# A change to a kernel

A Trainium2 kernel in Tile. Each change is traced through the code before it is run; then its result is given, and at the end why.

## The inputs

From the reference program:

~~~python
D_MODEL = 1024
BATCH = 1
SEQ = 1024
DEPTH = 1
GLA_HEADS = 4
GLA_DK = 64
GLA_DV = 128
GLA_RANK = 16
GLA_TAU = 16.0
GLA_CHUNK = 64
SGU_GROUPS = 4
SGU_DC = 128
SGU_CHUNK = 128
D_FF = 4 * D_MODEL
EPS = 1e-6
GLA_QK = GLA_HEADS * GLA_DK
GLA_V = GLA_HEADS * GLA_DV
SGU_W = SGU_GROUPS * SGU_DC
D_MIX = GLA_V + SGU_W
IN_SIZES = (GLA_QK, GLA_QK, GLA_V, GLA_V, GLA_RANK, GLA_RANK, SGU_W, SGU_W)
D_IN = GLA_QK * 2 + GLA_V * 2 + GLA_RANK * 2 + SGU_W * 2
SPLIT_POINTS = (GLA_QK, 2 * GLA_QK, 2 * GLA_QK + GLA_V, 2 * GLA_QK + 2 * GLA_V,
                2 * GLA_QK + 2 * GLA_V + GLA_RANK, 2 * GLA_QK + 2 * GLA_V + 2 * GLA_RANK,
                2 * GLA_QK + 2 * GLA_V + 2 * GLA_RANK + SGU_W)
_first_inputs = first_inputs
_narrow_inputs = first_inputs
D_MIX_2 = 2 * D_MODEL
D_SSM = D_MIX_2 // 2
SSM_HEAD_DIM = 64
SSM_HEADS = D_SSM // SSM_HEAD_DIM
SSM_GROUPS = 2
SSM_HEADS_PER_GROUP = SSM_HEADS // SSM_GROUPS
D_STATE = 128
D_CONV = 5
CHUNK = 128
def setup_inputs(seed=0):
    out = dict(first_inputs(seed))
    for name, value in second_inputs(seed + 1).items():
        if name != "x":
            out[name + "_2"] = value
    for name, value in third_inputs(seed + 2).items():
        if name != "x":
            out[name + "_3"] = value
    return out
def setup_inputs(seed=0):
    import zlib
    import numpy as np
    out = dict(_drawn_inputs(seed))
    spreads = {}
    factors = {}
    for name, (base, spread) in spreads.items():
        noise = np.random.default_rng([zlib.crc32(name.encode()), seed]).standard_normal(out[name].shape)
        drawn = base * np.exp(spread * noise) if base else spread * noise
        out[name] = __import__('jax').numpy.asarray(drawn.astype(out[name].dtype))
    for name, factor in factors.items():
        out[name] = (out[name] * factor).astype(out[name].dtype)
    return out
~~~

## The kernel

This version passes the check below. Parts that the changes do not touch are left out, as marked.

~~~python
import math
from contextlib import ExitStack
import numpy as np
import concourse.bass as bass
import concourse.tile as tile
from concourse import mybir
from concourse._compat import with_exitstack
from concourse.masks import make_identity
F32 = mybir.dt.float32
F32R = mybir.dt.float32r
BF16 = mybir.dt.bfloat16
U8 = mybir.dt.uint8
I32 = mybir.dt.int32
AF = mybir.ActivationFunctionType
OP = mybir.AluOpType
AX = mybir.AxisListType
PSUM = bass.MemoryType.PSUM
DRAM = bass.MemoryType.DRAM
S = 1024
NT = 8
ROW_BUFS = 34
LOW = 2000
A = 3
MAN = ('PE', 'DVE', 'Activation', 'Pool')
PCOLS = {}
# ... lines 26 to 34 left out
NPCOL = _n
class Kern:
    def __init__(self, ctx, tc, a):
# ... lines 38 to 41 left out
        self.cst = e(tc.tile_pool(name="cst", bufs=1))
        self.big = e(tc.tile_pool(name="big", bufs=2))
        self.rows = e(tc.tile_pool(name="rows", bufs=ROW_BUFS))
        self.sm = e(tc.tile_pool(name="sm", bufs=2))
        self.ps = e(tc.tile_pool(name="ps", bufs=2, space=PSUM))
        self.dr = e(tc.tile_pool(name="dr", bufs=1, space=DRAM))
        c = self.cst
        self.pv = c.tile([128, NPCOL], F32, name="pv")
        self.ident = c.tile([128, 128], F32, name="ident")
        make_identity(nc, self.ident)
    def consts(self):
        self.nc.sync.dma_start(self.pv, self.a["params"])
    def row(self, dt=F32, name="r", shape=(128, 1024)):
        return self.rows.tile(list(shape), dt, name=name, tag="row")
    def mm(self, shape=(128, 1024)):
        return self.ps.tile(list(shape), F32, name="mm", tag="mm")
    def tp(self, shape=(128, 4, 128)):
        return self.ps.tile(list(shape), F32, name="tp", tag="tp")
    def ax(self, shape=(128, 4, 128)):
        return self.ps.tile(list(shape), F32, name="ax", tag="ax")
    def small(self, shape, name, dt=F32, bufs=2):
        return self.sm.tile(list(shape), dt, name=name, tag=name, bufs=bufs)
    def p(self, name, i=0, n=1):
        o, w = PCOLS[name]
        return self.pv[:, o + i:o + i + n]
    def dram(self, name, shape, dt=F32):
        return self.dr.tile(list(shape), dt, name=name, tag=name)
    def bcast_row(self, name, n, off=0, dst=None):
        src = self.a[name]
        if dst is None:
            dst = self.row(name="bc_" + name)[:, :n]
        self.nc.sync.dma_start(dst, bass.AP(tensor=src.tensor, offset=src.offset + off, ap=[[0, 128], [1, n]]))
        return dst
    def weights(self, src, shape):
        nc = self.nc
        low = nc.gpsimd if self.pool_low else nc.vector
        raw = self.big.tile([128, 2048], F32, name="wraw", tag="wraw")
        nc.sync.dma_start(raw, src)
        hi = self.big.tile([128, 2048], F32R, name="whi", tag="whi")
        lo = self.big.tile([128, 2048], F32R, name="wlo", tag="wlo")
        for s in (slice(0, 1024), slice(1024, 2048)):
            nc.scalar.copy(hi[:, s], raw[:, s])
            low.tensor_sub(lo[:, s], raw[:, s], hi[:, s].bitcast(F32))
        v = lambda t: t.rearrange("p (k c) -> p k c", k=shape[0])
        return v(hi), v(lo)
    def mm3(self, out, lhs, rhs, first=True, last=True):
        t = self.nc.tensor
        t.matmul(out, lhs[0], rhs[0], start=first, stop=False)
        t.matmul(out, lhs[0], rhs[1], start=False, stop=False)
        t.matmul(out, lhs[1], rhs[0], start=False, stop=last)
    def proj_t(self, w, j, hT, m=128):
        out = self.mm((m, 1024))
        nk = len(hT)
        for h in range(2):
            for k in range(nk):
                s = slice(h * 512, h * 512 + 512)
                c = slice(j * m, j * m + m)
                self.mm3(out[:, s], (w[0][:, k, c], w[1][:, k, c]), (hT[k][0][:, s], hT[k][1][:, s]),
                         k == 0, k == nk - 1)
        return out
    def proj_t2(self, w, hT, mid=None):
        out = [self.mm(), self.mm()]
        for h in range(2):
            if h and mid:
                mid()
            s = slice(h * 512, h * 512 + 512)
            for j in range(2):
                c = slice(j * 128, j * 128 + 128)
                for k in range(8):
                    self.mm3(out[j][:, s], (w[0][:, k, c], w[1][:, k, c]), (hT[k][0][:, s], hT[k][1][:, s]), k == 0, k == 7)
        return out
    def proj_n(self, w, hT, toks, n, out=None):
        if out is None:
            out = self.mm((128, len(toks), n))
        nk = len(hT)
        for i, t in enumerate(toks):
            s = slice(t * 128, t * 128 + 128)
            for k in range(nk):
                self.mm3(out[:, i], (hT[k][0][:, s], hT[k][1][:, s]), (w[0][:, k], w[1][:, k]),
                         k == 0, k == nk - 1)
        return out
    def split(self, src, name="h", pool=False):
        hi, lo = self.row(F32R, name + "h"), self.row(F32R, name + "l")
        self.nc.scalar.copy(hi, src)
        (self.nc.gpsimd if pool else self.nc.vector).tensor_sub(lo, src, hi.bitcast(F32))
        return hi, lo
    def rsqrt(self, ssq, shape, scale, eps, name="rs"):
# ... lines 129 to 143 left out
    def rms_rows(self, X, t0, eps, out=None, n=2):
        rs = self.rms_stats(X, t0, eps, n)
        for i in range(n):
            self.nc.vector.tensor_scalar((out or X)[t0 + i], X[t0 + i], rs[:, i:i + 1], None, op0=OP.mult)
    def rms_stats(self, X, t0, eps, n=2):
        ssq = self.small([128, n], f"ssq{n}r", bufs=4)
        for i in range(n):
            self.nc.scalar.activation(self.sm.tile([128, 1024], BF16, name="junk", tag="cb"), X[t0 + i], AF.Square, accum_out=ssq[:, i:i + 1])
        return self.rsqrt(ssq, [128, n], 1.0 / 1024, eps, f"rs{n}r")
    def ln_stats(self, X, t0, eps, sums):
        m = self.small([128, 2], "lnm", bufs=4)
        self.nc.vector.tensor_scalar(m, sums, -1.0 / 1024, None, op0=OP.mult)
        ssq = self.small([128, 2], "ssq2r", bufs=4)
        for i in range(2):
            self.nc.scalar.activation(self.sm.tile([128, 1024], BF16, name="junk", tag="cb"), X[t0 + i], AF.Square, bias=m[:, i:i + 1], accum_out=ssq[:, i:i + 1])
        return m, self.rsqrt(ssq, [128, 2], 1.0 / 1024, eps, "rs2r")
    def new_hT(self):
        return [(self.row(F32R, "hTh"), self.row(F32R, "hTl")) for _ in range(8)]
    def turn(self, hT, half, xn, g, b=None):
        nc = self.nc
        xn = xn[half * 4:half * 4 + 4]
        for k in range(8):
            p = self.tp()
            for i in range(4):
                nc.tensor.transpose(p[:, i], xn[i][:, k * 128:k * 128 + 128], self.ident)
            s = slice(half * 512, half * 512 + 512)
            hi, lo = hT[k][0][:, s], hT[k][1][:, s]
            pf = p.rearrange("p a b -> p (a b)")
            gc = self.p(g, k)
            if b is None:
                nc.scalar.activation(hi, pf, AF.Copy, scale=gc)
                nc.vector.scalar_tensor_tensor(lo, pf, gc, hi.bitcast(F32), op0=OP.mult, op1=OP.subtract)
            else:
                f = self.row(name="lnf", shape=(128, 512))
                nc.scalar.activation(f, pf, AF.Identity, bias=self.p(b, k), scale=gc)
                nc.scalar.copy(hi, f)
                nc.vector.tensor_sub(lo, f, hi.bitcast(F32))
    def load_rows(self, src, ts=range(8)):
        X = []
        for t in ts:
            r = self.row(name="X")
            self.nc.sync.dma_start(r, src[t * 128:t * 128 + 128])
            X.append(r)
        return X
    def out_add(self, X, mixT, wname, g0, banks=False):
        for c in range(2):
            w = self.weights(self.a[wname][g0, c], (4, 512))
            for t0 in range(0, 8, 2):
                if banks:
                    for t in (t0, t0 + 1):
                        p = (self.ax if t % 2 else self.tp)((128, 1, 512))
                        self.proj_n(w, mixT, (t,), 512, p)
                        x = X[t][:, c * 512:c * 512 + 512]
                        self.nc.vector.tensor_add(x, p[:, 0], x)
                    continue
                p = self.proj_n(w, mixT, (t0, t0 + 1), 512)
                for i in range(2):
                    x = X[t0 + i][:, c * 512:c * 512 + 512]
                    self.nc.vector.tensor_add(x, p[:, i], x)
    def out_last(self, X, mixT, wname, done, pre, sums=None):
        w = [self.weights(self.a[wname + "_l"][i], (2, 1024)) for i in range(2)]
        for ts, ks in ((range(4), range(4)), (range(4, 8), range(2)), (range(4, 8), range(2, 4))):
            for t in ts:
                p = self.mm()
                for c in range(2):
                    s = slice(c * 512, c * 512 + 512)
                    for k in ks:
                        m = mixT[k]
                        tc = slice(t * 128, t * 128 + 128)
                        self.mm3(p[:, s], (m[0][:, tc], m[1][:, tc]), (w[k // 2][0][:, k % 2, s], w[k // 2][1][:, k % 2, s]),
                                 k == ks[0], k == ks[-1])
                if ks[-1] == 3 and sums is not None:
                    self.nc.vector.scalar_tensor_tensor(X[t], p, 0.0, X[t], op0=OP.add, op1=OP.add, accum_out=sums[:, t:t + 1])
                else:
                    self.nc.vector.tensor_add(X[t], p, X[t])
                if ks[-1] == 3:
                    done(t)
            if ks[-1] == 1:
                self.first = pre()
    def mix_load(self, d, k0):
        out = []
        for k in range(4):
            r = self.row(name="mixr")
            self.nc.sync.dma_start(r, d[k0 + k])
            out.append(r)
        return out
    def mix_rows(self, d, k0):
        return [self.split(r, "mx") for r in self.mix_load(d, k0)]
    def gate2(self, p, out):
        t = self.row(name="gt")
        self.nc.scalar.activation(t, p, AF.Tanh, scale=0.5)
        self.nc.vector.scalar_tensor_tensor(out, t, 1.0, p, op0=OP.add, op1=OP.mult)
def block(f):
    def g(K, X):
        with K.tc.tile_pool(name=f.__name__, bufs=1) as K.blk:
            return f(K, X)
    return g
@block
def block1(K, X):
    nc, a = K.nc, K.a
    hT = K.new_hT()
    mixd = K.dram("mixd1", [8, 128, 1024])
    gated = K.dram("gated1", [4, 128, 1024])
    kd, qd = K.dram("kd1", [4, 64, 1024]), K.dram("qd1", [4, 64, 1024])
    vd = K.dram("vd1", [4, 128, 8, 128])
    X, wv = [], []
# ... lines 250 to 264 left out
    waf = K.blk.tile([128, 8, 32], F32, name="waf")
    nc.sync.dma_start(waf, a["w_a1"])
    wah, wal = (K.blk.tile([128, 8, 32], F32R, name=n) for n in ("wah", "wal"))
# ... lines 268 to 270 left out
    aT = K.blk.tile([32, 1024], F32, name="aT")
    nc.scalar.copy(aT, p)
    w2 = K.blk.tile([32, 4, 128], F32, name="w2a")
# ... lines 274 to 276 left out
    scm = K.blk.tile([128, 1024], BF16, name="scm")
# ... lines 278 to 282 left out
    nc.gpsimd.iota(jp, pattern=[[1, 128]], base=0, channel_multiplier=-1, allow_small_or_imprecise_dtypes=True)
    mk = K.blk.tile([128, 2, 128], U8, name="mk1")
# ... lines 285 to 290 left out
    for dst, gi, sc in ((kd, 6, 1.0), (qd, 7, 0.125)):
        w = K.weights(a["w_in1"][gi], (8, 256))
        for j in range(2):
            p = K.proj_t(w, j, hT)
            r = K.row(name="kq")
            nc.scalar.activation(r, p, AF.Copy, scale=sc)
            nc.sync.dma_start(dst[2 * j:2 * j + 2].rearrange("h d t -> (h d) t"), r)
    v3 = lambda t: t.rearrange("p (n c) -> p n c", c=64)
    def decays(h):
        e, m = K.row(name="le"), K.row(name="lm")
        for s in range(2):
            sl = slice(s * 512, s * 512 + 512)
            p = K.ax((128, 512))
            nc.tensor.matmul(p, w2[:, h], aT[:, sl], start=True, stop=True)
            nc.scalar.activation(e[:, sl], p, AF.Abs, bias=K.p("ba", h))
            nc.vector.tensor_scalar(m[:, sl], p, K.p("ba", h), 0.0, op0=OP.add, op1=OP.min)
        nc.scalar.activation(e, e, AF.Exp, scale=-1.0)
        nc.scalar.activation(e, e, AF.Ln, bias=1.0)
        nc.vector.tensor_sub(m, m, e)
        c = K.row(name="cum")
        nc.vector.tensor_tensor_scan(c[0:64], scm[0:64], m[0:64], 0.0, op0=OP.mult, op1=OP.add)
        nc.vector.tensor_tensor_scan(c[64:128, ::-1], scm[64:128, ::-1], m[64:128, ::-1], 0.0, op0=OP.mult, op1=OP.add)
        return c
    def gla(h, c):
        kk, qq, V = K.row(name="kk"), K.row(name="qq"), K.row(name="V", shape=(128, 8, 128))
        for u in range(2):
            nc.sync.dma_start(kk[64 * u:64 * u + 64], kd[h])
            nc.sync.dma_start(qq[64 * u:64 * u + 64], qd[h])
        nc.sync.dma_start(V, vd[h])
        c3 = v3(c)
        cm, cl, dec = (K.small([128, 16], n) for n in ("cm", "cl", "dec"))
        nc.vector.tensor_copy(cm[0:64], c3[0:64, :, 32])
        nc.vector.tensor_copy(cm[64:128], c3[64:128, :, 31])
        nc.vector.tensor_copy(cl[0:64], c3[0:64, :, 63])
        nc.vector.tensor_copy(cl[64:128], c3[64:128, :, 0])
        nc.scalar.activation(dec, cl, AF.Exp, scale=1.0 / 16)
        qi, ki, kl = (K.row(name=n) for n in ("qi", "ki", "kl"))
        nc.vector.tensor_tensor(v3(kl), c3, cl[:, :, None].to_broadcast([128, 16, 64]), op=OP.subtract)
        nc.scalar.activation(kl, kl, AF.Exp, scale=-1.0 / 16)
        nc.vector.tensor_mul(kl, kl, kk)
        nc.vector.tensor_tensor(v3(qi), c3, cm[:, :, None].to_broadcast([128, 16, 64]), op=OP.subtract)
        nc.scalar.activation(ki, qi, AF.Exp, scale=-1.0 / 16)
        nc.vector.tensor_mul(ki, ki, kk)
        nc.scalar.activation(qi, qi, AF.Exp, scale=1.0 / 16)
        nc.vector.tensor_mul(qi, qi, qq)
        nc.scalar.activation(c, c, AF.Exp, scale=1.0 / 16)
        nc.gpsimd.tensor_mul(c, c, qq)
        qb = c
        kn = K.row(name="kn", shape=(128, 8, 128))
        for half in range(2):
            p = K.tp()
            for i in range(4):
                t = half * 4 + i
                nc.tensor.transpose(p[:, i], kl[:, t * 128:t * 128 + 128], K.ident)
            nc.scalar.copy(kn[:, half * 4:half * 4 + 4], p)
        kv = [K.row(name="kv", shape=(128, 8, 128)) for _ in range(2)]
        for q in range(2):
            for u in range(2):
                p = K.ax()
                pr = slice(64 * u, 64 * u + 64)
                for i in range(4):
                    t = q * 4 + i
                    nc.tensor.matmul(p[:, i], kn[pr, t], V[pr, t], start=True, stop=True)
                nc.scalar.copy(kv[q][:, u::2], p)
        AT = K.row(name="AT", shape=(128, 8, 128))
        nc.gpsimd.memset(AT, 0.0)
        for half in range(2):
            for dr in range(2):
                p = K.ax()
                for i in range(4):
                    s = slice((half * 4 + i) * 128, (half * 4 + i) * 128 + 128)
                    pr = slice(64 * dr, 64 * dr + 64)
                    nc.tensor.matmul(p[:, i], ki[pr, s], qi[pr, s], start=True, stop=True)
                nc.vector.copy_predicated(AT[:, half * 4:half * 4 + 4], mk[:, dr:dr + 1].to_broadcast([128, 4, 128]), p)
        Si = [K.row(name="Si", shape=(128, 8, 128)) for _ in range(2)]
        at = lambda L, n: L[n // 8][:, n % 8]
        nc.gpsimd.memset(at(Si, 0)[0:64], 0.0)
        nc.gpsimd.memset(at(Si, 15)[64:128], 0.0)
# ... lines 369 to 389 left out
        return on
    def gla_out(h, on):
        gt = K.row(name="gl")
        nc.sync.dma_start(gt, gated[h])
        for half in range(2):
            p = K.tp()
            for i in range(4):
                nc.tensor.transpose(p[:, i], on[:, half * 4 + i], K.ident)
            s = slice(half * 512, half * 512 + 512)
            nc.vector.scalar_tensor_tensor(gt[:, s], p.rearrange("p a b -> p (a b)"), hg[:, h:h + 1], gt[:, s], op0=OP.mult, op1=OP.mult)
        return gt
    def gates(g):
        w = K.weights(a["w_in1"][4 + g], (8, 256))
        for j in range(2):
            p = K.proj_t(w, j, hT)
            r = K.row(name="g1")
            K.gate2(p, r)
            nc.sync.dma_start(gated[2 * g + j], r)
    wsT = K.blk.tile([128, 4, 128], F32, name="wsT")
    nc.sync.dma_start(wsT, a["wsT"])
    bsB = K.blk.tile([128, 4, 128], F32, name="bsB")
    K.bcast_row("bs", 512, dst=bsB.rearrange("p a b -> p (a b)"))
    sv = [K.row(name="sv", shape=(128, 2, 512)) for _ in range(4)]
    def sgu_v(g):
        w = K.weights(a["w_in1"][g], (8, 256))
        for q in range(2):
            p = K.proj_n(w, hT, range(q * 4, q * 4 + 4), 256)
            for i in range(2):
                nc.scalar.activation(sv[q * 2 + i][:, :, g * 256:g * 256 + 256], p[:, 2 * i:2 * i + 2], AF.Gelu)
    def sgu_norm():
        for r in range(4):
            f = sv[r].rearrange("p a (g c) -> p (a g) c", g=4)
            sq = K.row(name="svsq", shape=(128, 8, 128))
            nc.gpsimd.tensor_mul(sq, f, f)
            ssq = K.small([128, 8], "ssq8")
            nc.vector.tensor_reduce(ssq, sq, axis=AX.X, op=OP.add)
            rs = K.rsqrt(ssq, [128, 8], 1.0 / 128, 1e-6, "rs8")
            nc.vector.tensor_tensor(f, f, rs[:, :, None].to_broadcast([128, 8, 128]), op=OP.mult)
    def sgu(n):
        w = K.weights(a["w_in1"][2 + n], (8, 256))
        for j in range(2):
            g = 2 * n + j
            p = K.proj_t(w, j, hT)
            su = K.row(name="su")
            nc.scalar.activation(su, p, AF.Gelu)
            mx = K.row(name="sgu")
            for h in range(2):
                p = K.ax()
                for i in range(4):
                    t = h * 4 + i
                    nc.tensor.matmul(p[:, i], sv[t // 2][:, t % 2, g * 128:g * 128 + 128], wsT[:, g], start=True, stop=True)
                o = mx[:, h * 512:h * 512 + 512]
                nc.vector.scalar_tensor_tensor(o.rearrange("p (a b) -> p a b", a=4), p, K.p("sgug", g),
                                               bsB[:, g:g + 1].to_broadcast([128, 4, 128]), op0=OP.mult, op1=OP.add)
            nc.gpsimd.tensor_mul(mx, mx, su)
            nc.sync.dma_start(mixd[4 + g], mx)
    C = [decays(0), decays(1)]
    gates(0)
    o = gla(0, C[0])
    sgu_v(0)
    sgu_v(1)
    sgu_norm()
    mix = [gla_out(0, o)]
    C.append(decays(2))
    o = gla(1, C[1])
    sgu(0)
    gates(1)
    mix.append(gla_out(1, o))
    C.append(decays(3))
    o = gla(2, C[2])
    sgu(1)
    mix.append(gla_out(2, o))
    o = gla(3, C[3])
    X = K.load_rows(a["x"])
    K.out_add(X, K.mix_rows(mixd, 4), "w_out1", 1)
    mix.append(gla_out(3, o))
    xn = {}
    def done(t):
        if t == 5:
            K.turn(hT, 0, [xn[i] for i in range(4)], "nmlp")
        if t % 2:
            for i in (t - 1, t):
                xn[i] = K.row(name="xn")
            K.rms_rows(X, t - 1, 1e-6, xn)
    def mlp1(u):
        return K.weights(a["w_mlp1"][u], (8, 256))
    mix = [K.split(m, "mx") for m in mix]
    del hT
    hT = K.new_hT()
    K.out_last(X, mix, "w_out1", done, lambda: mlp1(0))
    K.dbg("x_mix", X)
    del mix
    for g in range(8):
        h1 = []
        for u in range(2):
            w = mlp1(2 * g + u) if g + u else K.first
            first = K.proj_t2(w, hT, lambda: K.turn(hT, 1, [xn.pop(i, None) for i in range(8)], "nmlp")) if g + u == 0 else None
            for j in range(2):
                p = first[j] if first else K.proj_t(w, j, hT)
                r, s = K.row(name="mr"), K.row(name="ms")
                hi, lo = K.row(F32R, "m1h"), K.row(F32R, "m1l")
# ... lines 491 to 493 left out
                nc.vector.tensor_sub(lo, s, hi.bitcast(F32))
                h1.append((hi, lo))
        if g < 7:
            K.out_add(X, h1, "w_mlp2", g, banks=True)
    del hT
    return X, h1
ALPHA = 2.0 ** 0.25
LAM_INIT = 0.8 - 0.6 * math.exp(0.0)
def token_sums(K, sq, ones):
    p = K.ax((128, 8, 1))
    for t in range(8):
        K.nc.tensor.matmul(p[:, t], sq[:, t * 128:t * 128 + 128], ones[:, 0:1], start=True, stop=True)
    return p[:, :, 0]
def spread(K, f, hf):
    p = K.ax()
    for j in range(4):
        K.nc.tensor.matmul(p[:, j], f[:, hf * 4 + j:hf * 4 + j + 1].to_broadcast([128, 128]), K.ident, start=True, stop=True)
    return p.rearrange("p a b -> p (a b)")
@block
def block2(K, X):
    nc, a = K.nc, K.a
    X, h1 = X
# ... lines 516 to 520 left out
    sums = K.blk.tile([128, 8], F32, name="sums")
    hT = K.new_hT()
    def done(t):
        if t == 5:
            K.turn(hT, 0, X, "leg", "leb")
        if t % 2:
            rs = K.rms_stats(X, t - 1, 1e-6)
            for i in range(2):
                x = X[t - 1 + i]
                nc.vector.scalar_tensor_tensor(x, x, rs[:, i:i + 1], gB, op0=OP.mult, op1=OP.mult, accum_out=sums[:, t - 1 + i:t + i])
            m, rs = K.ln_stats(X, t - 1, 1e-5, sums[:, t - 1:t + 1])
            for i in range(2):
                x = X[t - 1 + i]
                nc.vector.tensor_scalar(x, x, m[:, i:i + 1], rs[:, i:i + 1], op0=OP.add, op1=OP.mult)
    K.out_last(X, h1, "w_mlp2", done, lambda: K.weights(a["w_xbc"][4], (8, 256)))
    del h1
    def second():
        K.turn(hT, 1, X, "leg", "leb")
        for t in range(8):
            nc.gpsimd.tensor_mul(X[t], X[t], gA)
            nc.gpsimd.tensor_add(X[t], X[t], bA)
            nc.sync.dma_start(hd[t], X[t])
    xd = K.dram("xd", [8, 128, 1024])
    cwh = K.blk.tile([128, 72], F32, name="cwh")
# ... lines 545 to 547 left out
    BN = [K.row(name="BN", shape=(128, 4, 2, 128)) for _ in range(2)]
# ... lines 549 to 585 left out
    sb = lambda n: K.blk.tile([128, 8, 32], F32, name=n)
    dt, acs, dec, wst, eac = sb("dt"), sb("acs"), sb("dec"), sb("wst"), sb("eac")
    waf = K.blk.tile([128, 8, 32], F32, name="waf")
    nc.sync.dma_start(waf, a["w_dt"])
    wah, wal = (K.blk.tile([128, 8, 32], F32R, name=n) for n in ("wah", "wal"))
# ... lines 591 to 598 left out
    pb = K.blk.tile([128, 32 + 32 + 16], F32, name="pb")
# ... lines 600 to 622 left out
    nc.gpsimd.iota(jp, pattern=[[1, 128]], base=0, channel_multiplier=-1, allow_small_or_imprecise_dtypes=True)
    tri = K.blk.tile([128, 2, 128], F32, name="tri")
    nc.vector.tensor_scalar(tri[:, 0], jp, 0.0, None, op0=OP.is_ge)
    nc.vector.tensor_scalar(tri[:, 1], jp, 0.0, None, op0=OP.is_le)
    ones = K.blk.tile([128, 128], F32, name="ones")
# ... lines 628 to 670 left out
    sg = K.blk.tile([128, 1], F32, name="sgl")
# ... lines 672 to 674 left out
    lam = K.blk.tile([128, 2], F32, name="lam")
# ... lines 676 to 678 left out
    nlam = K.blk.tile([128, 1], F32, name="nlam")
    nc.vector.scalar_tensor_tensor(nlam, lam[:, 1:2], -LAM_INIT, lam[:, 0:1], op0=OP.add, op1=OP.subtract)
    dist = K.blk.tile([128, 1920], mybir.dt.float16, name="dist")
    for s in range(2):
        jt = K.row(name="jt", shape=(128, 960))
        nc.gpsimd.iota(jt, pattern=[[1, 960]], base=960 * s - 896, channel_multiplier=-1, allow_small_or_imprecise_dtypes=True)
# ... lines 685 to 688 left out
    mixd = K.dram("mixd2", [16, 128, 1024])
    def z_group(g):
        w = K.weights(a["w_z"][g], (8, 256))
        for q in range(2):
            p = K.proj_n(w, hT, range(q * 4, q * 4 + 4), 256)
            r = K.row(name="z", shape=(128, 4, 256))
            K.gate2(p.rearrange("p a b -> p (a b)"), r.rearrange("p a b -> p (a b)"))
            nc.sync.dma_start(zd[q * 4:q * 4 + 4].rearrange("t p c -> p t c")[:, :, g * 256:g * 256 + 256], r)
# ... lines 697 to 726 left out
    ssg = K.blk.tile([128, 8], F32, name="ssg")
    nc.vector.tensor_scalar(ssg, K.p("ssg", 0, 8), 0.5, None, op0=OP.mult)
    def ssd_chunk(c):
# ... lines 730 to 759 left out
        for g in range(2):
            M = []
            for d in range(2):
                R = K.row(name="R", shape=(128, 8, 128))
# ... lines 764 to 798 left out
    def load_ops(h):
        out, raw, parts = [], [], []
        def loads():
            for r in range(2):
                if h:
                    t = K.big.tile([128, 2, 1024], F32, name="qk", tag="wlo")
                    f = [t[:, 0], t[:, 1]]
                else:
                    f = [K.row(name="qk") for _ in range(2)]
                for i, d in enumerate((qd, kd)):
                    for u in range(2):
                        nc.sync.dma_start(f[i][64 * u:64 * u + 64], d[h][64 * r:64 * r + 64])
                raw.append(f)
        def query(r):
            q = K.row(F32R, "Q")
            nc.scalar.copy(q, raw[r][0])
            nc.gpsimd.tensor_sub(q[64:128], raw[r][0][64:128], q[64:128].bitcast(F32))
            out.append((q,))
        def key(r):
            out[r] += K.split(raw[r][1], "K", pool=True)
        def value():
            v = K.row(name="vv", shape=(128, 8, 128))
            nc.sync.dma_start(v, vd[h])
            out.append(v)
# ... lines 823 to 833 left out
    def scores(i, r):
        h, qt = divmod(i, 8)
        q, kh, kl = ops[h][r]
        p = K.mm()
        ql = q[:, qt * 128:qt * 128 + 128]
        for s in range(2):
            ks = slice(s * 512, s * 512 + 512)
            nc.tensor.matmul(p[:, ks], ql, kh[:, ks], start=True, stop=False)
            nc.tensor.matmul(p[:, ks], ql, kl[:, ks], start=False, stop=True)
        S[i, r] = p
    def least(i, r):
        h, qt = divmod(i, 8)
        p = S.pop((i, r))
        e = K.row(name="sc")
        mn = K.small([128, 1], f"mn{r}", bufs=4)
        nc.vector.tensor_tensor_reduce(e, p, dist[:, 896 - qt * 128:1920 - qt * 128], scale=2.0 ** -(h + 1), scalar=3.0e38,
                                       op0=OP.add, op1=OP.min, accum_out=mn)
        E.setdefault(i, []).append((e, mn))
    def exps(i, r):
        h, qt = divmod(i, 8)
        e, mn = E[i][r]
        nc.scalar.activation(e, e, AF.Exp, scale=-1.0, bias=mn, accum_out=Zs[h][:, qt, r:r + 1])
    def combine(i):
        h, qt = divmod(i, 8)
        e0, e1 = (x[0] for x in E.pop(i))
        Z = K.small([128, 1], "Z", bufs=4)
# ... lines 860 to 871 left out
    def turn(i, s):
        if i % 2 == 0 and s == 0:
            wT[i // 2] = K.big.tile([128, 8, 256], F32, name="wT", tag="whi")
        p = K.tp()
        for b in range(4):
            kt = s * 4 + b
            nc.tensor.transpose(p[:, b], W[i][:, kt * 128:kt * 128 + 128], K.ident)
        if s:
            del W[i]
        nc.scalar.copy(wT[i // 2][:, s * 4:s * 4 + 4, i % 2 * 128:i % 2 * 128 + 128], p)
    def values(n, s):
        h = n // 4
        if s == 0:
            pv[n] = K.ax((128, 256))
        for kt in range(s * 4, s * 4 + 4):
            nc.tensor.matmul(pv[n], ops[h][2][:, kt], wT[n][:, kt], start=kt == 0, stop=kt == 7)
        if s:
            if n % 4 == 0:
                oT[h] = K.row(name="oT")
            nc.scalar.copy(oT[h][:, n % 4 * 256:n % 4 * 256 + 256], pv.pop(n))
            del wT[n]
# ... lines 893 to 916 left out
    W, Zs, oT, E, S, wT, pv, ends, mix = {}, {}, {}, {}, {}, {}, {}, [], []
    with K.tc.manual_schedule(engines={getattr(mybir.EngineType, e) for e in MAN}):
        scores(0, 0)
        for i in range(64 + A + 12):
            if i == 58:
                X = K.load_rows(hd.rearrange("t p c -> (t p) c"))
# ... lines 923 to 966 left out
def block3(K, X):
    nc, a = K.nc, K.a
    X, mix = X
    xd = K.dram("xd3", [8, 128, 1024])
    yd, cgd, hgd = (K.dram(n, [8, 128, 1024]) for n in ("yd3", "cgd3", "hgd3"))
    mixd = K.dram("mixd3", [8, 128, 1024])
    gB, bB = K.bcast_row("ln_g2", 1024), K.bcast_row("ln_b2", 1024)
    sums = K.blk.tile([128, 8], F32, name="sums3")
    hT = K.new_hT()
    def done(t):
        if t == 5:
            K.turn(hT, 0, X, "ln3")
        if t % 2:
            m, rs = K.ln_stats(X, t - 1, 1e-5, sums[:, t - 1:t + 1])
            for i in range(2):
                x = X[t - 1 + i]
                nc.vector.scalar_tensor_tensor(x, x, m[:, i:i + 1], gB, op0=OP.add, op1=OP.mult)
                nc.vector.scalar_tensor_tensor(x, x, rs[:, i:i + 1], bB, op0=OP.mult, op1=OP.add)
                nc.sync.dma_start(xd[t - 1 + i], x)
            K.rms_rows(X, t - 1, 1e-6)
    K.out_last(X, mix, "w_out2", done, lambda: K.weights(a["w_c"][0], (8, 256)), sums)
    del mix
    lbt = K.blk.tile([128, 4, 8], F32, name="lbt")
    l0, l1 = K.p("lb", 0, 8), K.p("lb", 8, 8)
# ... lines 991 to 996 left out
    nc.vector.tensor_mul(lbt[:, 0:2], lbt[:, 0:2], lbt[:, 2:3].to_broadcast([128, 2, 8]))
    lb, oml = lbt[:, 0], lbt[:, 1]
    ong = K.blk.tile([128, 8], F32, name="ong")
    nc.vector.tensor_scalar(ong, K.p("on", 0, 8), 0.25, None, op0=OP.mult)
    ctr = K.blk.tile([128, 128], F32, name="ctr")
    nc.vector.tensor_scalar(ctr, K.ident, 1.0 / 128, None, op0=OP.subtract)
    ones = K.blk.tile([128, 32], F32, name="ones3")
    nc.gpsimd.memset(ones, 1.0)
    lvm = K.blk.tile([128, 6, 512], U8, name="lvm")
    jx, js, jt = (K.row(name=n, shape=(128, 512)) for n in ("jx", "js", "jt"))
    for l in range(6):
        m = 1 << l
        nb = 64 // m
        nc.gpsimd.iota(jx.rearrange("p (a b c) -> p a b c", a=8, b=nb), pattern=[[0, 8], [2 * m, nb], [0, m]], base=0,
                       channel_multiplier=-1, allow_small_or_imprecise_dtypes=True)
        nc.vector.tensor_scalar(js, jx, 0.0, None, op0=OP.is_le)
        nc.vector.tensor_scalar(jt, jx, float(-m), None, op0=OP.is_gt)
        nc.vector.tensor_tensor(lvm[:, l], js, jt, op=OP.mult)
    def conv_in(j):
        w = K.weights(a["w_c"][j], (8, 256)) if j else K.first
        pv, pg = K.proj_t2(w, hT, None if j else lambda: K.turn(hT, 1, X, "ln3"))
        v = K.row(name="cv3")
        nc.scalar.activation(v, pg, AF.Sigmoid)
        nc.vector.tensor_mul(v, pv, v)
        wc = lambda i: K.p("cw3", 31 * j + i)
        y = K.row(name="cy3")
        with K.tc.high_priority(offset=-LOW):
            nc.scalar.activation(y, v, AF.Identity, scale=wc(30), bias=K.p("cb3", j))
            for i in range(30):
                o = 30 - i
                nc.vector.scalar_tensor_tensor(y[:, o:], v[:, :1024 - o], wc(i), y[:, o:], op0=OP.mult, op1=OP.add)
        return y
    def conv_out(j, y):
        sq = K.row(name="csq")
        for s in range(2):
            p = K.ax((128, 512))
            sl = slice(s * 512, s * 512 + 512)
            nc.tensor.matmul(p, ctr, y[:, sl], start=True, stop=True)
            nc.scalar.copy(y[:, sl], p)
            nc.scalar.activation(sq[:, sl], p, AF.Square)
        rs = K.rsqrt(token_sums(K, sq, ones), [128, 8], 1.0 / 128, 1e-6, "rs8")
        for hf in range(2):
            sl = slice(hf * 512, hf * 512 + 512)
            nc.vector.tensor_tensor(y[:, sl], spread(K, rs, hf), y[:, sl], op=OP.mult)
        nc.scalar.activation(y, y, AF.Identity, scale=K.p("cng", j), bias=K.p("cnb", j))
        nc.scalar.activation(sq, y, AF.Tanh, scale=0.5)
        nc.vector.scalar_tensor_tensor(y, sq, 1.0, y, op0=OP.add, op1=OP.mult)
        nc.sync.dma_start(yd[j], y)
    def gate_group(name, g, dst):
        w = K.weights(a[name][g], (8, 256))
        for j in range(2):
            p = K.proj_t(w, j, hT)
            r = K.row(name="g3")
            K.gate2(p, r)
            nc.sync.dma_start(dst[2 * g + j], r)
    def hgrn_v(g):
        w = K.weights(a["w_hi"][g], (8, 256))
        V = [K.row(name="v3", shape=(128, 4, 2, 128)) for _ in range(2)]
        for q in range(2):
            p = K.proj_n(w, hT, range(q * 4, q * 4 + 4), 256)
            nc.scalar.copy(V[q].rearrange("p a b c -> p (a b c)"), p.rearrange("p a b -> p (a b)"))
        return V
    def hgrn(h, V):
        vt = lambda t: V[t // 4][:, t % 4, h % 2]
        w = K.weights(a["w_hqf"][h], (8, 256))
        p = K.proj_t(w, 0, hT)
        q = K.row(name="q3")
        K.gate2(p, q)
        p = K.proj_t(w, 1, hT)
        F, k, G = K.row(name="F"), K.row(name="k3"), K.row(name="G")
# ... lines 1067 to 1070 left out
        AT = K.row(name="AT3", shape=(128, 8, 128))
        for half in range(2):
            p = K.ax()
            for i in range(4):
                s = slice((half * 4 + i) * 128, (half * 4 + i) * 128 + 128)
                nc.tensor.matmul(p[:, i], k[:, s], q[:, s], start=True, stop=True)
            nc.vector.tensor_tensor(AT[:, half * 4:half * 4 + 4], p, K.ident[:, None, :].to_broadcast([128, 4, 128]), op=OP.mult)
        nc.gpsimd.memset(G, 1.0)
        for l in range(6):
            m = 1 << l
            b4 = lambda t: t.rearrange("p (n u m) -> p n u m", u=2, m=m)
            Qx = K.row(name="Qx", shape=(128, 512))
            Q3 = Qx.rearrange("p (n m) -> p n m", m=m)
# ... lines 1084 to 1107 left out
        for qq in range(2):
# ... lines 1109 to 1119 left out
        for half in range(2):
            p = K.ax()
            for i in range(4):
                t = half * 4 + i
                nc.tensor.matmul(p[:, i], AT[:, t], vt(t), start=True, stop=False, skip_group_check=True)
                for u in range(2):
                    n = 2 * t + u
                    if n:
                        nc.tensor.matmul(p[64 * u:64 * u + 64, i], q[:, n * 64:n * 64 + 64], at(kv, n - 1), start=False, stop=True, skip_group_check=True)
            nc.scalar.copy(on[:, half * 4:half * 4 + 4], p)
        sq = K.row(name="sq3", shape=(128, 8, 128))
        nc.gpsimd.tensor_mul(sq, on, on)
# ... lines 1132 to 1136 left out
        nc.sync.dma_start(gt, hgd[h])
        mx = K.row(name="mx3")
        for half in range(2):
            p = K.tp()
            for i in range(4):
                nc.tensor.transpose(p[:, i], on[:, half * 4 + i], K.ident)
            s = slice(half * 512, half * 512 + 512)
            nc.vector.scalar_tensor_tensor(mx[:, s], p.rearrange("p a b -> p (a b)"), ong[:, h:h + 1], gt[:, s], op0=OP.mult, op1=OP.mult)
        nc.sync.dma_start(mixd[h], mx)
    for g in range(4):
        y0 = conv_in(2 * g)
        V = hgrn_v(g)
        gate_group("w_hg", g, hgd)
        if g:
            conv_out(2 * g - 1, y1)
        hgrn(2 * g, V)
        y1 = conv_in(2 * g + 1)
        gate_group("w_cg", g, cgd)
        conv_out(2 * g, y0)
        hgrn(2 * g + 1, V)
    conv_out(7, y1)
    yT = []
    for j in range(8):
        r = K.row(name="yr")
        nc.sync.dma_start(r, yd[j])
        yT.append(K.split(r, "y"))
    X = []
    mixT = []
    for t in range(8):
        r = K.row(name="X")
        nc.sync.dma_start(r, xd[t])
        X.append(r)
    for g in range(4):
        w = K.weights(a["w_pw2"][g], (8, 256))
        for j in range(2):
            b = 2 * g + j
# ... lines 1173 to 1180 left out
    mix = K.mix_rows(mixd, 4)
    del hT, yT, mixT
    hT = K.new_hT()
    xn = {}
    def done(t):
        if t == 5:
            K.turn(hT, 0, [xn[i] for i in range(4)], "peg")
        if t % 2:
            for i in (t - 1, t):
                xn[i] = K.row(name="xn")
            K.rms_rows(X, t - 1, 1e-6, xn)
    def pg(g):
        return K.weights(a["w_pg"][g], (8, 256))
    K.out_last(X, mix, "w_out3", done, lambda: pg(0))
    del mix
    wp, pT = [], []
    def gate(w, q):
        s = K.row(name="pgs", shape=(128, 4, 256))
        nc.scalar.activation(s, K.proj_n(w, hT, range(q * 4, q * 4 + 4), 256), AF.Sigmoid)
        return s
    def embed(p, t, cs):
        for k in range(2):
            K.mm3(p, (pT[k][0][:, t * 128:t * 128 + 128], pT[k][1][:, t * 128:t * 128 + 128]),
                  (wp[k][0][:, cs], wp[k][1][:, cs]), k == 0, k == 1)
    def add(s, g, q):
        cs = slice(g * 256, g * 256 + 256)
        p = K.mm((128, 4, 256))
        for i in range(4):
            embed(p[:, i], q * 4 + i, cs)
        nc.vector.tensor_mul(s, p, s)
        for i in range(4):
            x = X[q * 4 + i][:, cs]
            nc.gpsimd.tensor_add(x, x, s[:, i])
    w = [K.first, pg(1)]
    s = [gate(w[g], 0) for g in range(2)]
    K.turn(hT, 1, [xn.pop(i, None) for i in range(8)], "peg")
    for l, src in ((wp, "w_pp"), (pT, "pT")):
        r = K.big.tile([128, 2, 1024], F32, name="wpp", tag="wraw")
# ... lines 1219 to 1227 left out
    gB = K.bcast_row("final_g3", 1024, dst=K.big.tile([128, 1024], F32, name="gB3", tag="wraw"))
# ... lines 1229 to 1245 left out
def _cols(w, order, n=256):
    w = w.reshape(8, 128, w.shape[-1])
    return np.ascontiguousarray(np.stack([w[:, :, c:c + n].transpose(1, 0, 2).reshape(128, 8 * n) for c in order]))
def _rows4(w):
    g = w.shape[0] // 512
    w = w.reshape(g, 4, 128, 2, 512)
    return np.ascontiguousarray(w.transpose(0, 3, 2, 1, 4).reshape(g, 2, 128, 2048))
def _rows2(w):
    return np.ascontiguousarray(w.reshape(2, 2, 128, 1024).transpose(0, 2, 1, 3).reshape(2, 128, 2048))
def _kcol(v):
    return v.reshape(-1, 128).T
def layout(i):
    i = {k: np.asarray(v) for k, v in i.items()}
    o = {}
    o["x"] = np.ascontiguousarray(i["x"][0])
    w = i["w_in"][0]
    o["w_in1"] = _cols(w, [2080, 2336, 1568, 1824, 1024, 1280, 256, 0, 512, 768])
    o["w_a1"] = np.ascontiguousarray(w[:, 1536:1568].reshape(8, 128, 32).transpose(1, 0, 2))
    o["w_a2f"] = np.ascontiguousarray(i["w_a2_fwd"][0].reshape(16, 4, 64))
    o["w_a2b"] = np.ascontiguousarray(i["w_a2_bwd"][0].reshape(16, 4, 64))
    o["wsT"] = np.ascontiguousarray(i["w_s"][0].transpose(2, 0, 1))
    o["bs"] = np.ascontiguousarray(i["b_s"][0].reshape(-1))
    o["w_out1"] = _rows4(i["w_out"][0])
    o["w_out1_l"] = _rows2(i["w_out"][0][0:512])
    o["w_mlp1"] = _cols(i["w_mlp1"][0], range(0, 4096, 256))
    o["w_mlp2"] = _rows4(i["w_mlp2"][0])
    o["w_mlp2_l"] = _rows2(i["w_mlp2"][0][3584:4096])
    o["final_norm_g"] = np.ascontiguousarray(i["final_norm_g"])
    w = i["w_in_2"][0]
    o["w_z"] = _cols(w, range(0, 1024, 256))
    o["w_xbc"] = _cols(w, range(1024, 2560, 256))
    o["w_dt"] = np.ascontiguousarray(w[:, 2560:2592].reshape(8, 128, 32).transpose(1, 0, 2))
    for n, c in (("q", 2592), ("k", 3616), ("v", 4640), ("g", 5664)):
        o["w_" + n] = _cols(w, range(c, c + 1024, 256))
    o["w_out2"] = _rows4(i["w_out_2"][0])
    o["w_out2_l"] = _rows2(i["w_out_2"][0][1536:2048])
    o["ln_emb_g"], o["ln_emb_b"] = i["ln_emb_g_2"], i["ln_emb_b_2"]
    o["dt_bias"] = np.concatenate([i["dt_bias_fwd_2"][0], i["dt_bias_bwd_2"][0]])
# ... lines 1284 to 1294 left out
    o["w_cg"] = _cols(w, range(2048, 3072, 256))
    o["w_hi"] = _cols(w, range(5120, 6144, 256))
    o["w_hg"] = _cols(w, range(6144, 7168, 256))
    o["w_pw2"] = _cols(i["w_pw2_3"][0], range(0, 1024, 256))
# ... lines 1299 to 1323 left out
def tile_three_blocks(ctx, tc, a):
    K = Kern(ctx, tc, a)
    K.dbg = lambda name, X: None
    X = block1(K, None)
    X = block2(K, X)
    block3(K, X)
def kernel(**inputs):
# ... lines 1331 to 1334 left out
    for name, v in layout(inputs).items():
        v = np.ascontiguousarray(v)
        arrays[f"in_{name}_dram"] = v
        a[name] = nc.dram_tensor(f"in_{name}_dram", v.shape, mybir.dt.from_np(v.dtype), kind="ExternalInput").ap()
    a["out"] = nc.dram_tensor("out_0_dram", (S, 1024), F32, kind="ExternalOutput").ap()
# ... lines 1340 to 1344 left out
~~~

## The check

Each version is built for the chip and then run in the instruction-level simulator with its race detector on. The run must end, and the outputs must be finite and agree with the reference within bounds. A version can fail by a data race, a semaphore race, a deadlock, NaN or inf, wrong values, a read of memory that it has not written, or a refusal by the build. The simulator fills memory that was never written with NaN and refuses most reads of bytes that still belong to an earlier tile. Tile gives a tile its slot at its first write; tiles of one tag take their slots in the order in which the code first writes them, while other ready work may be reordered; a deadlock over slots is found when the kernel is built. The race detector takes semaphore waits and drains, with what follows from them, as order. Queue order serves between TensorE's matmuls and transposes, except in the row-tile case below; on another engine it does not order a compute instruction's write after an earlier compute instruction's read, whatever the distance. It also counts as data races, when nothing orders them, two engines on one PSUM bank and 32-partition quadrant, reads included; two matmuls from different row tiles of one tiling mode into one bank and quadrant; and two Pool instructions in which different Q7 cores both read or both write the same 16 partitions, the cores being counted from each operand's start partition. A wait on an engine's compute instruction covers its earlier compute instructions. Most reads of SBUF or PSUM bytes last written under another tensor's name are refused, padding included.

## Change 1, to the kernel above

~~~diff
--- before.py
+++ after.py
@@ -217,7 +217,8 @@
                 else:
                     self.nc.vector.tensor_add(X[t], p, X[t])
                 if ks[-1] == 3:
-                    done(t)
+                    with self.tc.high_priority():
+                        done(t)
             if ks[-1] == 1:
                 self.first = pre()
     def mix_load(self, d, k0):
@@ -311,12 +312,14 @@
         nc.vector.tensor_tensor_scan(c[0:64], scm[0:64], m[0:64], 0.0, op0=OP.mult, op1=OP.add)
         nc.vector.tensor_tensor_scan(c[64:128, ::-1], scm[64:128, ::-1], m[64:128, ::-1], 0.0, op0=OP.mult, op1=OP.add)
         return c
-    def gla(h, c):
+    def gla_load(h):
         kk, qq, V = K.row(name="kk"), K.row(name="qq"), K.row(name="V", shape=(128, 8, 128))
         for u in range(2):
             nc.sync.dma_start(kk[64 * u:64 * u + 64], kd[h])
             nc.sync.dma_start(qq[64 * u:64 * u + 64], qd[h])
         nc.sync.dma_start(V, vd[h])
+        return kk, qq, V
+    def gla_prep(c, kk, qq):
         c3 = v3(c)
         cm, cl, dec = (K.small([128, 16], n) for n in ("cm", "cl", "dec"))
         nc.vector.tensor_copy(cm[0:64], c3[0:64, :, 32])
@@ -335,7 +338,8 @@
         nc.vector.tensor_mul(qi, qi, qq)
         nc.scalar.activation(c, c, AF.Exp, scale=1.0 / 16)
         nc.gpsimd.tensor_mul(c, c, qq)
-        qb = c
+        return dec, qi, ki, kl
+    def gla(h, qb, V, dec, qi, ki, kl):
         kn = K.row(name="kn", shape=(128, 8, 128))
         for half in range(2):
             p = K.tp()
@@ -443,26 +447,39 @@
                                                bsB[:, g:g + 1].to_broadcast([128, 4, 128]), op0=OP.mult, op1=OP.add)
             nc.gpsimd.tensor_mul(mx, mx, su)
             nc.sync.dma_start(mixd[4 + g], mx)
-    C = [decays(0), decays(1)]
+    C, L, o, mix = [None] * 4, [None] * 4, [None] * 4, []
+    def start(h):
+        C[h] = decays(h)
+        L[h] = gla_load(h)
+    def run(h):
+        P = gla_prep(C[h], *L[h][:2])
+        o[h] = gla(h, C[h], L[h][2], *P)
+        C[h] = L[h] = None
+    def end(h):
+        mix.append(gla_out(h, o[h]))
+        o[h] = None
+    start(0)
     gates(0)
-    o = gla(0, C[0])
+    run(0)
+    start(1)
     sgu_v(0)
+    end(0)
+    run(1)
+    start(2)
     sgu_v(1)
     sgu_norm()
-    mix = [gla_out(0, o)]
-    C.append(decays(2))
-    o = gla(1, C[1])
+    end(1)
+    run(2)
+    gates(1)
+    start(3)
+    end(2)
     sgu(0)
-    gates(1)
-    mix.append(gla_out(1, o))
-    C.append(decays(3))
-    o = gla(2, C[2])
+    run(3)
     sgu(1)
-    mix.append(gla_out(2, o))
-    o = gla(3, C[3])
     X = K.load_rows(a["x"])
-    K.out_add(X, K.mix_rows(mixd, 4), "w_out1", 1)
-    mix.append(gla_out(3, o))
+    end(3)
+    K.out_add(X, [K.split(m, "mx") for m in mix], "w_out1", 0)
+    mix = K.mix_rows(mixd, 4)
     xn = {}
     def done(t):
         if t == 5:
@@ -473,7 +490,6 @@
             K.rms_rows(X, t - 1, 1e-6, xn)
     def mlp1(u):
         return K.weights(a["w_mlp1"][u], (8, 256))
-    mix = [K.split(m, "mx") for m in mix]
     del hT
     hT = K.new_hT()
     K.out_last(X, mix, "w_out1", done, lambda: mlp1(0))
@@ -1003,18 +1019,19 @@
     ones = K.blk.tile([128, 32], F32, name="ones3")
     nc.gpsimd.memset(ones, 1.0)
     lvm = K.blk.tile([128, 6, 512], U8, name="lvm")
-    jx, js, jt = (K.row(name=n, shape=(128, 512)) for n in ("jx", "js", "jt"))
-    for l in range(6):
-        m = 1 << l
-        nb = 64 // m
-        nc.gpsimd.iota(jx.rearrange("p (a b c) -> p a b c", a=8, b=nb), pattern=[[0, 8], [2 * m, nb], [0, m]], base=0,
-                       channel_multiplier=-1, allow_small_or_imprecise_dtypes=True)
-        nc.vector.tensor_scalar(js, jx, 0.0, None, op0=OP.is_le)
-        nc.vector.tensor_scalar(jt, jx, float(-m), None, op0=OP.is_gt)
-        nc.vector.tensor_tensor(lvm[:, l], js, jt, op=OP.mult)
-    def conv_in(j):
+    def level_masks():
+        jx, js, jt = (K.row(name=n, shape=(128, 512)) for n in ("jx", "js", "jt"))
+        for l in range(6):
+            m = 1 << l
+            nb = 64 // m
+            nc.gpsimd.iota(jx.rearrange("p (a b c) -> p a b c", a=8, b=nb), pattern=[[0, 8], [2 * m, nb], [0, m]], base=0,
+                           channel_multiplier=-1, allow_small_or_imprecise_dtypes=True)
+            nc.vector.tensor_scalar(js, jx, 0.0, None, op0=OP.is_le)
+            nc.vector.tensor_scalar(jt, jx, float(-m), None, op0=OP.is_gt)
+            nc.vector.tensor_tensor(lvm[:, l], js, jt, op=OP.mult)
+    def conv_in(j, mid=None):
         w = K.weights(a["w_c"][j], (8, 256)) if j else K.first
-        pv, pg = K.proj_t2(w, hT, None if j else lambda: K.turn(hT, 1, X, "ln3"))
+        pv, pg = K.proj_t2(w, hT, mid)
         v = K.row(name="cv3")
         nc.scalar.activation(v, pg, AF.Sigmoid)
         nc.vector.tensor_mul(v, pv, v)
@@ -1049,12 +1066,12 @@
             r = K.row(name="g3")
             K.gate2(p, r)
             nc.sync.dma_start(dst[2 * g + j], r)
-    def hgrn_v(g):
-        w = K.weights(a["w_hi"][g], (8, 256))
-        V = [K.row(name="v3", shape=(128, 4, 2, 128)) for _ in range(2)]
-        for q in range(2):
+    def hgrn_v(g, w=None, qs=(0, 1)):
+        w = w or K.weights(a["w_hi"][g], (8, 256))
+        V = [K.row(name="v3", shape=(128, 4, 2, 128)) for q in qs]
+        for q in qs:
             p = K.proj_n(w, hT, range(q * 4, q * 4 + 4), 256)
-            nc.scalar.copy(V[q].rearrange("p a b c -> p (a b c)"), p.rearrange("p a b -> p (a b)"))
+            nc.scalar.copy(V[q - qs[0]].rearrange("p a b c -> p (a b c)"), p.rearrange("p a b -> p (a b)"))
         return V
     def hgrn(h, V):
         vt = lambda t: V[t // 4][:, t % 4, h % 2]
@@ -1143,9 +1160,20 @@
             s = slice(half * 512, half * 512 + 512)
             nc.vector.scalar_tensor_tensor(mx[:, s], p.rearrange("p a b -> p (a b)"), ong[:, h:h + 1], gt[:, s], op0=OP.mult, op1=OP.mult)
         nc.sync.dma_start(mixd[h], mx)
+    V = [K.row(name="v3", shape=(128, 4, 2, 128))]
+    def mid():
+        w = K.weights(a["w_hi"][0], (8, 256))
+        for i in range(2):
+            p = K.ax((128, 2, 256))
+            K.proj_n(w, hT, (2 * i, 2 * i + 1), 256, p)
+            nc.scalar.copy(V[0][:, 2 * i:2 * i + 2].rearrange("p a b c -> p (a b c)"), p.rearrange("p a b -> p (a b)"))
+        K.turn(hT, 1, X, "ln3")
+        V.append(w)
     for g in range(4):
-        y0 = conv_in(2 * g)
-        V = hgrn_v(g)
+        y0 = conv_in(2 * g, None if g else mid)
+        V = hgrn_v(g) if g else V[:1] + hgrn_v(0, V[1], (1,))
+        if not g:
+            level_masks()
         gate_group("w_hg", g, hgd)
         if g:
             conv_out(2 * g - 1, y1)
@@ -1266,7 +1294,7 @@
     o["wsT"] = np.ascontiguousarray(i["w_s"][0].transpose(2, 0, 1))
     o["bs"] = np.ascontiguousarray(i["b_s"][0].reshape(-1))
     o["w_out1"] = _rows4(i["w_out"][0])
-    o["w_out1_l"] = _rows2(i["w_out"][0][0:512])
+    o["w_out1_l"] = _rows2(i["w_out"][0][512:1024])
     o["w_mlp1"] = _cols(i["w_mlp1"][0], range(0, 4096, 256))
     o["w_mlp2"] = _rows4(i["w_mlp2"][0])
     o["w_mlp2_l"] = _rows2(i["w_mlp2"][0][3584:4096])
~~~

### Trace

1. The hunks, in the diff's order.
- `out_last`: `done(t)` runs under `self.tc.high_priority()`. This touches blocks 1, 2 and 3 (tags "row", "tp", "cb", "lnm", "ssq2r" among others).
- `gla` is split into `gla_load` (rows kk, qq, V), `gla_prep` (cm, cl, dec, qi, ki, kl) and `gla`.
- Block 1's driver is reordered through `start`, `run` and `end`. `out_add` now takes the GLA rows with `w_out1` group 0, and `out_last` takes the SGU rows.
- The late `mix` split is removed.
- The `lvm` construction moves into `level_masks()`.
- `conv_in` gains `mid`, and `hgrn_v` gains `w` and `qs`.
- Block 3 gets a `mid()` that projects tokens 0..511 through two "ax" tiles.
- `w_out1_l` becomes rows 512:1024.

2. Do weights and activations still pair? `_rows4` reshapes the 1024 rows to g=2, so `a["w_out1"][0, c]` is rows 0..511. The `out_add` operand is the split of `gla_out(0..3)`, appended in order 0, 1, 2, 3 by `end`. `out_last` reads `mixd[4..7]`, written by `sgu`, against rows 512..1023. Before the change the pairing was the mirror image: SGU with `w_out1` group 1, GLA with rows 0:512. The sum is the same up to rounding order.

3. Are values written before they are read in block 1? `gates(0)` writes `gated[0..1]` and precedes `end(0)` and `end(1)`. `gates(1)` precedes `end(2)` and `end(3)`. `sgu_v(0)`, `sgu_v(1)` and `sgu_norm` precede `sgu(0)`. `kd`, `qd` and `vd` are filled before the driver. `mixd[4..5]` comes from `sgu(0)` and `mixd[6..7]` from `sgu(1)`, both before `K.mix_rows(mixd, 4)`. Tile tracks these accesses.

4. Do Python names hold? `mix` is now a free variable of `end`, and `o`, `C`, `L` are list cells. `mix` is rebound only after `end(3)`, and `del mix` on a cell is legal. `sgu` has its own local `o`. `gla` receives `qb, V, dec, qi, ki, kl`, and the printed body uses just those plus outer names. Part of `gla` is left out, so its remaining names cannot be checked.

5. Can 34 row slots deadlock in block 1? Slots go by first write, and release follows the last accessor.
- `run(0)`: hT 16, plus c, kk, qq, V, qi, ki, kl = 23, then kn 24.
- `run(1)`: hT 16, sv 4, mix 1, C/L 4, qi/ki/kl 3 = 28, kn 29.
- `run(2)`: 16 + 4 + 2 + 4 + 3 = 29, kn 30.
- `run(3)`: 16 + 4 + 3 + 4 + 3 = 30, kn 31.

The earlier code's `gla(2)` held hT 16, sv 4, mix 2, C[2], C[3], then kk, qq, V, qi, ki, kl: 30, kn 31. Rows outside the head are 23 in both (mix 3 now, against mix 2 plus C[3] then). The left-out rows of `gla` therefore sit on the same base.

6. Does `start(h)` ahead of other work add a peak? After `run(1)`: hT 16, sv 4, mix 1, on 1 = 22. `decays(2)` adds e, m, c = 25; e and m end there, and three loads give 26. `sgu_norm` adds one temporary. `sgu(0)` runs with 16 + 4 + 3 + 4 = 27 plus su and mx, each ended by its own DMA or multiply. None of these releases needs a row beyond those counted.

7. The block 1 tail: after `sgu(1)` there are hT 16, sv 4, mix 3, on 1 and X 8 = 32 at most. hT and sv end inside `sgu(1)`, which needs no later row. Then X 8, GLA rows 4, splits 8, loads 4 and new splits 8 total 32 even if nothing is released. In `out_last` at `done(5)`: X 8, hT 16, mix[2] and mix[3] 4, xn[0..3] 4 = 32, then xn[4], xn[5] = 34. A plain sum would count all 8 mix rows, but mix[0] and mix[1] were last read in the `range(4, 8), range(2)` pass. It just fits, and xn[6], xn[7] take rows freed after the half-0 turn.

8. Can `high_priority` break an order? It ranks ready work, while dependencies and the code order of first writes within a tag remain. Could a turn hold both "tp" banks while waiting for hT rows that wait on something needing "tp"? In block 1, hT's predecessors in the row order are xn[0..3], the inputs of the transposes, so they are already written. The mix[0], mix[1] releases depend on mm matmuls and DVE adds, not on "tp". In block 2, hT and lnf rows follow X and h1, already produced. The context manager is the one `conv_in` uses with an offset.

9. `gla_prep` keeps cm, cl and dec in two-buffer tags. Each head's `dec` is created and consumed inside one `run`, as one call did before, so no third is needed at once.

10. Block 3's `mid()`. `proj_t2` calls it at h=1, after both mm tiles' first halves.
- `K.weights(a["w_hi"][0], ...)` needs one of two whi/wlo slots. `K.first` took the slot of `out_last`'s w[0]; w[1]'s frees after the last `out_last` pass. `K.first` survives for h=1, and no weights call intervenes before `hgrn_v` uses V[1].
- i=0 covers tokens 0 and 1, i=1 covers 2 and 3: hT columns 0..511, written by the half-0 turn in `done(5)`.
- PSUM: `K.ax((128, 2, 256))` is 512 fp32, one bank. Do the two starts in a bank clobber each other? The Trainium skill's PSUM page says a start clears bits, not data, and harm needs two open groups; group i=0 is complete before i=1 starts, so its sums remain.
- The ScalarE copy follows the whole tile's writes through Tile and reads 512 values into V[0][:, 2i:2i+2], also 512. ScalarE may read PSUM.
- The half-1 turn comes before h=1 reads columns 512..1023.

11. Does V assemble properly? `V.append(w)` gives [row, w]. `hgrn_v(0, V[1], (1,))` evaluates after `conv_in`; a nonempty tuple is true, one row is created, q=1 writes V[0] of the new list with tokens 4..7. `V[:1] +` that list holds both halves. For g>0, qs[0]=0 restores the old indexing. Both v3 rows are fully written before `hgrn`.

12. `level_masks()` at g=0 precedes `gate_group` and `hgrn(0, V)`, so `lvm` is written before `hgrn(0, V)` can read it. Its three rows meet hT 16, V 2, and conv rows: well under 34. The closure needs only lvm and K.

13. Weighing: no pairing, slot, bank or first-write fault stands. The riskiest access is `mid()`'s first-half projection, closed by the half-0 turn in `done(5)` and by the complete groups per "ax" bank; second is the 34-row fit at `done(5)`, unchanged by the swap. A residual risk is the scheduler's reordering under the new priority and the left-out `gla` lines. The forecast is a pass.

Verdict before the run: it passes the check (chance of passing: 83 in 100).

### Result

The version passed the check.

## Why change 1 passed

A near version produced NaN or inf:

~~~text
NonfiniteError: gated1_98 has 131072 nan elements, 100%
~~~

From that version to this one:

~~~diff
--- before.py
+++ after.py
@@ -471,8 +471,8 @@
     end(1)
     run(2)
-    sgu(0)
+    gates(1)
     start(3)
     end(2)
-    gates(1)
+    sgu(0)
     run(3)
     sgu(1)
~~~

The reordered driver could most easily have broken at the DRAM tile `gated1`. `gates(g)` stores `gated[2 * g + j]`, so `gates(1)` writes slices 2 and 3. `end(h)` calls `gla_out`, which loads slice h with `nc.sync.dma_start(gt, gated[h])`. Tile orders a read after writes that the code has already issued; it cannot wait for a write that comes later in the code. So `gates(1)` must stand before `end(2)`, and here it does: `run(2)`, `gates(1)`, `start(3)`, `end(2)`. `gates(0)` likewise precedes `end(0)` and `end(1)`.

The near version had `sgu(0)` in that place and `gates(1)` after `end(2)`, so head 2 loaded a slice that nothing had written. Its message reports `gated1_98` with 131072 NaN elements, 100%. That is 128 × 1024, one whole slice of the `[4, 128, 1024]` tile. The message names the tile but not the slice; from the order it is likely slice 2, since `gates(1)` still came before `end(3)`. The rule is the check's: memory never written is NaN. Swapping the two calls also moves `sgu(0)`, but its inputs `sv` and its weights are ready in either place.

On a chip. No chip run of this version is shown, and a pass in the simulator leaves that open.

The trace in hindsight. The forecast was right. Step 3 decided it: "`gates(1)` precedes `end(2)` and `end(3)`" is the very order that the near version lacks, though step 13 ranked `mid()` and the 34-row fit as riskier. One step is false in a detail: step 12's "The closure needs only lvm and K" leaves out `nc`, which `level_masks` also uses; `block3` binds it at its start, so nothing breaks. The counts hold: 16 + 4 + 3 + 4 + 3 = 30 and 31 with `kn`; 8 + 16 + 4 + 4 = 32, then 34. Step 3's claim that `vd` is filled before the driver rests on left-out lines, and so do step 4's names in `gla`, step 5's base for the rest of `gla`, and step 9's use of `dec`. The pass settles the doubts of step 13 for the simulator: the new priority built without a slot deadlock, and the left-out lines of `gla` fit the new arguments.

To carry over. When a change reorders calls that exchange data through a DRAM tile whose slices are each stored once, list for each slice the call that stores it and check that it stands, in code order, before every call that loads that slice.
